# A change to a kernel

A Trainium2 kernel in raw Bass. Each change is traced through the code before it is run; then its result is given, and at the end why.

## The inputs

From the reference program:

~~~python
D_MODEL = 1024
BATCH = 1
SEQ = 256
DEPTH = 1
GRID_W = 64
CTX_LEN = 256
RET_HEADS = 8
RET_QK_DIM = 128
RET_V_DIM = 256
RET_QK = RET_HEADS * RET_QK_DIM
RET_V = RET_HEADS * RET_V_DIM
RET_CHUNK = 128
ROPE_BASE = 10000.0
CONV_DIM = D_MODEL
CONV_WIDTH = 31
N_BRANCHES = 2
N_GROUPS = 4
EXPERTS_PER_GROUP = 8
N_EXPERTS = N_GROUPS * EXPERTS_PER_GROUP
EXPERT_TOP_K = 2
EXPERT_FF = 512
LN_EPS = 1e-5
ALPHA = (2.0 * DEPTH) ** 0.25
BETA = (8.0 * DEPTH) ** -0.25
Q_OFF = 0
K_OFF = Q_OFF + RET_QK
V_OFF = K_OFF + RET_QK
G_OFF = V_OFF + RET_V
GLU_OFF = G_OFF + RET_V
GATE_OFF = GLU_OFF + 2 * CONV_DIM
IN_COLS = GATE_OFF + N_BRANCHES * D_MODEL
EPS = 1e-6
CHUNK = 128
GM_GROUPS = 8
GM_GROUP_DIM = 64
GM_WIDTH = GM_GROUPS * GM_GROUP_DIM
WINDOW = 128
Q_HEADS = 8
KV_HEADS = 2
Q_PER_KV = Q_HEADS // KV_HEADS
HEAD_DIM = 64
ATTN_WIDTH = Q_HEADS * HEAD_DIM
KV_WIDTH = KV_HEADS * HEAD_DIM
REL_BUCKETS = 32
REL_MAX_EXACT = REL_BUCKETS // 2
REL_MAX_DIST = 128
TOP_K = 2
def setup_inputs(seed=0):
    out = dict(first_inputs(seed))
    for name, value in second_inputs(seed + 1).items():
        if name != "x":
            out[name + "_2"] = value
    return out
def setup_inputs(seed=0):
    import zlib
    import numpy as np
    out = dict(_drawn_inputs(seed))
    spreads = {}
    factors = {'b_ada': 6.688,
     'b_in': 5.553,
     'conv_dw_b': 8.0,
     'conv_ln_g': 26.888,
     'conv_ln_b': 50.034,
     'b_conv_out': 39.945,
     'b_mix_out': 13.141,
     'b_router_grp': 23.813,
     'b_router_exp': 27.188,
     'ln2_b': 2.965,
     'attn_norm_g_2': 3.647,
     'gm_v_norm_g_2': 31.41,
     'gm_b_spatial_2': 20.75,
     'attn_sinks_2': 34.176,
     'router_group_b_2': 26.672,
     'router_expert_b_2': 31.264,
     'ln1_b': 3.247,
     'ffn_norm_g_2': 8.0,
     'router_group_w_2': 3.119,
     'router_expert_w_2': 3.538,
     'expert_w_gate_2': 2.738}
    for name, (base, spread) in spreads.items():
        noise = np.random.default_rng([zlib.crc32(name.encode()), seed]).standard_normal(out[name].shape)
        drawn = base * np.exp(spread * noise) if base else spread * noise
        out[name] = __import__('jax').numpy.asarray(drawn.astype(out[name].dtype))
    for name, factor in factors.items():
        out[name] = (out[name] * factor).astype(out[name].dtype)
    return out
~~~

## The kernel

This version passes the check below. Parts that the changes do not touch are left out, as marked.

~~~python
from contextlib import ExitStack
import numpy as np
import concourse.bass as bass
from concourse import mybir
F32 = mybir.dt.float32
ALU = mybir.AluOpType
ACT = mybir.ActivationFunctionType
AX = mybir.AxisListType
P = 128
D = 1024
L = 256
DT = D // P
LT = L // P
HEADS, DV = 8, 256
TAPS = 31
HALO = TAPS // 2
# ... lines 17 to 41 left out
    for kind in kinds:
# ... lines 43 to 67 left out
CCOLS, NC = columns(("ident", 128), ("ones", 128), ("pick", 9), ("cos", 256), ("sin", 256), ("dpos", 512),
# ... lines 69 to 76 left out
def make_jobs():
    jobs, loads, dense = [], [], 0
# ... lines 79 to 90 left out
    def experts(n):
        for e in range(EXPERTS[n] - 1):
            for q in range(3):
                jobs.append(dict(src=f"moe{n}", b=3 * e + q, kind="moe", half=0, w=len(loads), i=len(jobs)))
# ... lines 95 to 101 stand in the diff
    for n, (phase, parts) in enumerate(order):
        for src, count, kinds in parts:
            first = sum(x["src"] == src for x in loads)
# ... lines 105 to 111 stand in the diff
                    loads.append(dict(src=src, b=b, bay=3 if (src, b) == ("ret", 3) else bay_of(phase)))
        experts(n)
    last_of = {j["w"]: j["i"] for j in jobs}
    pieces = [w for w, x in enumerate(loads) if x["src"] == "piece"]
    last_of |= {w: last_of[pieces[-1]] for w in pieces}
    for w, x in enumerate(loads):
        before = [v for v in range(w) if loads[v]["bay"] == x["bay"]]
# ... lines 119 to 122 left out
def build(nc, a):
    jobs, J, loads, last_of = make_jobs()
    first_of_moe = [J[f"moe{n}", 0, 0] for n in range(2)]
    with ExitStack() as ctx:
# ... lines 127 to 136 left out
        uT = sb("uT", [P, DT, L])
        RA = sb("RA", [P, 2 * DT, L])
        KQ = sb("KQ", [P, 2 * DT, L])
        kT, qT = KQ[:, 0:DT, :], KQ[:, DT:2 * DT, :]
        Kc = sb("Kc", [P, DT, L])
        Vc = sb("Vc", [P, 2 * DT, L])
        V = sb("V", [P, 2 * DT, L])
        biasr = sb("biasr", [P, 2, 512])
        ZC = sb("ZC", [P, DT * (L + 2 * HALO) + DT * L])
        zpad = ZC[:, 0:DT * (L + 2 * HALO)].rearrange("p (a n) -> p a n", a=DT)
        conv = ZC[:, DT * (L + 2 * HALO):].rearrange("p (a n) -> p a n", a=DT)
        extra = sb("extra", [P, 7 * 512])
        small = sb("small", [P, 7, 1024])
        raw, Eqd, Eqb, Ddec, kw, Pc, Ph = (small[:, i, :].rearrange("p (a n) -> p a n", a=4) for i in range(7))
# ... lines 151 to 163 left out
        rs = sb("rs", [P, L])
        rt = biasr[:, :, :].rearrange("p a n -> p (a n)")
        def flat(t):
            return t[:, :, :].rearrange("p a n -> p (a n)")
# ... lines 168 to 180 left out
        dead = const[:, CCOLS["cos"]:CCOLS["cos"] + 2560]
# ... lines 182 to 187 left out
        ys, S = mw[:, 0:512], mw[:, 512:768]
# ... lines 189 to 218 left out
        ctxT, ucT = RA[:, 0:DT], RA[:, DT:2 * DT]
# ... lines 220 to 230 left out
        raw2 = rawf.rearrange("p (a n) -> p a n", a=LT)
        PP = [ctx.enter_context(nc.psum_tensor(f"PP{i}", [P, 4, L], F32)) for i in range(2)]
        MB = [ctx.enter_context(nc.psum_tensor(f"MB{i}", [P, 2, L], F32)) for i in range(4)]
        held = J["mix", 0, 0]["pair"]
        assert held == J["out2", 0, 0]["pair"]
        bank = [flat(PP[(held + i // 2) % 2])[:, 512 * (i % 2):512 * (i % 2 + 1)] for i in range(4)]
# ... lines 237 to 248 left out
        PPt = [p[:, :, :].rearrange("p a n -> p (a n)").rearrange("p (a n) -> p a n", a=LT) for p in PP]
# ... lines 250 to 257 left out
        ORDER, _ = columns(("key", 13), ("rank", 13), ("ids", 13), ("offs", 16), ("base", 16), ("cap", 16))
# ... lines 259 to 275 left out
        dve_own, act_own = sem("dve_own"), sem("act_own")
# ... lines 277 to 280 left out
        sums_made, seventh, seven_kept = sem("sums_made"), sem("seventh"), sem("seven_kept")
        bias_full = [sem("bias_full0"), sem("bias_full1")]
        dec_arg, dec_ready, eq_ready, sc_ps, p_sb, pc_sb, o_ps, o_kept = (sem(n) for n in (
            "dec_arg", "dec_ready", "eq_ready", "sc_ps", "p_sb", "pc_sb", "o_ps", "o_kept"))
        var_ready, std_ready, g_silu, ret_ready, ret_turned, ret_kept = (sem(n) for n in (
            "var_ready", "std_ready", "g_silu", "ret_ready", "ret_turned", "ret_kept"))
        mix_in = sem("mix_in")
        LN = {k: sem(f"ln_{k}") for k in ("in", "mean", "centred", "squared", "squares", "summed", "rooted", "divided", "out_a", "out_v")}
# ... lines 289 to 307 left out
        def out_wait(eng):
            ln_wait(eng, "out_a", 1)
            ln_wait(eng, "out_v", 1)
        def ln_say(eng, ins, step, value):
            ins.then_inc(LN[step], 1)
            ln_wait(eng, step, value)
        def w_wait(eng, w):
            eng.wait_ge(w_full[loads[w]["bay"]], (32 if loads[w]["bay"] >= 7 else 16) * (loads[w]["nth"] + 1))
        def tail_bays(n):
            return TAILS[f"moe{n}"]
        piece = [w for w, x in enumerate(loads) if x["src"] == "piece"]
# ... lines 319 to 336 stand in the diff
        bias_step = flat(sT)[:, 0:L]
        ret_halves = [[[retT[:, 8 * j + 4 * k:8 * j + 4 * k + 4, P * t:P * (t + 1)] for k in range(2)] for t in range(LT)] for j in range(2)]
        ret_homes = ([four(extra[:, 2048 + 512 * i:2560 + 512 * i]) for i in range(3)] + [four(dead[:, 2048:2560])] +
                     [four(flat(KQ)[:, 2048 + 512 * i:2560 + 512 * i]) for i in range(4)])
        ret_sums = [ret_homes[4 * j:4 * j + 4] for j in range(2)]
        ORDER_OF_SUMS = ([("u", q) for q in range(5)] + [("w", i, q) for i in range(G7) for q in range(5)] + [("s", q) for q in range(4)] +
                         [("w", i, q, 0) for i in range(G7, S7 + 2) for q in range(4)] +
# ... lines 344 to 350 stand in the diff
            src, b = SEVEN[i]
            return J[src, 2 * b + 1 if src == "ret" else b, 0]
        def seven_wait(eng, i, p):
            if p == 6:
                eng.wait_ge(job_done, seven_job(i)["i"] + 1)
# ... lines 356 to 373 stand in the diff
            eng.wait_ge(job_done, j["i"] + 1)
        class Own:
# ... lines 376 to 390 left out
        def _(sp):
            expert = [None]
            def load(w):
                x = loads[w]
                if x["prev"] is not None:
                    sp.wait_ge(job_done, last_of[x["prev"]] + 1)
                s = a["w_" + x["src"]]
                bay = bays[x["bay"]]
                block = s[x["b"]]
                if x["src"] == "moe1" and x["b"] >= 3 * FIXED:
                    step = x["b"] // 3
                    if x["b"] % 3 == 0:
                        if step == FIXED:
                            sp.wait_ge(moe[1]["items_ready"], 2)
                        expert[0] = sp.value_load(tab[0:1, 40 + step:41 + step], min_val=0, max_val=EXPERTS[1] - 1)
                    block = s[bass.ds(3 * expert[0] + x["b"] % 3, 1)].rearrange("a p n -> p (a n)")
                if x["bay"] >= 7:
                    sp.dma_start(bay[0], block[:, 0:bay[2]]).then_inc(w_full[x["bay"]], 16)
                    sp.dma_start(bay[1], block[:, bay[2]:BLK]).then_inc(w_full[x["bay"]], 16)
                    return
                sp.dma_start(bay[:, 0:s.shape[2]], block).then_inc(w_full[x["bay"]], 16)
            PARTS = (("wg_full", None, "gate_done"), ("wu_full", "wu_rest", "up_done"), ("wd_full", "wd_rest", "down_done"))
            def last_experts(n):
# ... lines 414 to 418 left out
                sp.wait_ge(job_done, max(last_of[w] for w in range(end) if loads[w]["bay"] in own) + 1)
# ... lines 420 to 449 left out
            load(9)
            job_wait(sp, J["glu", 2, 0])
            sp.dma_start(ctxT, a["ctxT"]).then_inc(ld_c, 16)
            for w in range(10, at[0]):
# ... lines 454 to 462 stand in the diff
                    job_wait(sp, J["ret", 3, 0])
                elif loads[w]["bay"] == 5:
                    sp.wait_ge(ret_turned, 6)
                elif loads[w]["bay"] == 6:
                    job_wait(sp, J["cout", 1, 0])
# ... lines 468 to 478 left out
            for w in range(at[2], at[3]):
                bay = loads[w]["bay"] if w <= at[2] + SPARE else None
                if bay == 7:
                    job_wait(sp, J["gates2", 3, 0])
                elif bay == 3:
                    sp.wait_ge(b2["b_ps"], 2)
                elif bay == 6:
                    job_wait(sp, J["pa", 0, 1])
                elif bay == 5:
                    job_wait(sp, J["out2", 1, 0])
# ... lines 489 to 498 left out
        def _(pool):
# ... lines 500 to 506 left out
            job_wait(pool, J["glu", 0, 0])
# ... lines 508 to 510 left out
            for n in range(14):
                if n >= 2:
                    pool.wait_ge(seven_kept, 7 * (n + 1))
                pool.dma_start(biasr[:, n % 2, :], a["bias_rows"][:, n * 512:(n + 1) * 512].partition_broadcast(P)
                               ).then_inc(bias_full[n % 2], 16)
            job_wait(pool, J["moe0", SPARE_USES[-1], 0])
# ... lines 517 to 525 left out
            job_wait(pool, J["gates2", 3, 0])
# ... lines 527 to 532 left out
        def _(act):
# ... lines 534 to 549 left out
            for b in range(4):
                j = J["glu", b, 0]
                job_wait(act, j)
                act.wait_ge(ld_vec, 16)
                if b >= 2:
                    kept = J["glu", b - 2, 0]
                    act.wait_ge(pair_free[kept["pair"]], kept["use"] + 1)
# ... lines 557 to 563 left out
            def raw_copy(r, src, b, bias):
                j = J[src, b, 0]
                job_wait(act, j)
                if r:
                    act.wait_ge(rope_done, r)
                else:
                    last = J["glu", 3, 0]
                    act.wait_ge(pair_free[last["pair"]], last["use"] + 1)
# ... lines 572 to 581 left out
            for b in range(2):
                act.wait_ge(seven_kept, 7 * (b + 1))
# ... lines 584 to 625 left out
            for b in range(4):
# ... lines 627 to 630 left out
                act.wait_ge(seven_kept, 7 * (G7 + b + 1))
                nc.scalar.activation(gate_raw[b % 2], gate_raw[b % 2], ACT.Silu).then_inc(g_silu, 1)
# ... lines 633 to 635 left out
            for b in range(4):
                act.wait_ge(seven_kept, 7 * (S7 + b + 1))
                gate = gates_t[:, :, 512 * b:512 * (b + 1)]
                nc.scalar.activation(gate, gate, ACT.Sigmoid).then_inc(g_silu, 1)
            for half in range(2):
                ln_wait(act, "centred", half + 1)
                h = slice(4 * half, 4 * half + 4)
                nc.scalar.activation(SQ1[:, h, :], conv[:, h, :], ACT.Square).then_inc(LN["squared"], 1)
            nc.scalar.activation(warm, cst("eps", 1), ACT.Sqrt)
            ln_wait(act, "summed", 1)
            nc.scalar.activation(rs[:, :], MB[1][:, 0, :], ACT.Sqrt, bias=cst("eps", 2)[:, 0:1]).then_inc(LN["rooted"], 1)
# ... lines 647 to 656 left out
            def route_and_experts(n):
# ... lines 658 to 724 left out
                job_wait(act, J[f"moe{n}", 0, 0])
# ... lines 726 to 736 left out
                for k in range(E - 1):
                    if k:
                        job_wait(act, J[f"moe{n}", 3 * k, 0])
# ... lines 740 to 762 left out
                    for nth, (w, kind, _) in enumerate(steps[k + 1] if k + 2 < E else [(WINDOWS[n], "M", 0)]):
                        place = 32 + k + 1 if nth else k + 1
                        at = act.value_load(tab[0:1, place:place + 1], min_val=0, max_val=512)
                        if nth == 0:
# ... lines 767 to 770 left out
                            job_wait(act, J[f"moe{n}", 3 * k + 1, 0])
# ... lines 772 to 811 left out
            nc.scalar.activation(rs[:, :], MB[3][:, 0, :], ACT.Sqrt, bias=cst("eps", 2)[:, 1:2]).then_inc(n2["rooted"], 1)
            def copy_job(src, out, func, b=0, **kw):
                j = J[src, b, 0]
                job_wait(act, j)
# ... lines 816 to 821 left out
            nc.scalar.activation(rs[:, 0:2], rs[:, 0:2], ACT.Sqrt).then_inc(b2["vstd"], 1)
            j = J["kv2", 0, 0]
            job_wait(act, j)
# ... lines 825 to 842 left out
            nc.scalar.activation(Kct[:, 1, 512:1024], acc[1][1], ACT.Copy, scale=r_("rd")[:, 1:2]).then_inc(fin["scaled"], 1)
            act.wait_ge(fin["scaled"], 2)
# ... lines 845 to 851 stand in the diff
                W, out, kind = W_of(j), PP[j["pair"]], j["kind"]
                if kind == "ada":
                    for k in range(DT):
                        at, late = 32 * (k % 4), j["b"] - 4
                        ins = pe.matmul(out[at:at + 32, 0:2, :].rearrange("p a n -> p (a n)"), sT[:, k, 8 - late:40 - late],
                                        W[:, k * 512:(k + 1) * 512], start=k < 4 and late == 0, stop=k >= 4 and late == 7,
                                        tile_position=(0, at))
                elif kind in ("cm8", "cm8c", "cm4"):
                    K = {"cm4": 4}.get(kind, 8)
                    X = {"cm8": {"mix": m_first, "out2": mT, "u2": yT}.get(j["src"], uT), "cm8c": ucT,
                         "cm4": {"pa": conv[:, 4:8], "pb": Eqd}.get(j["src"])}[kind]
                    width = 4096 // K
                    order = (0, 2, 1, 3) if between is not None else range(4)
                    for nth, c in enumerate(order):
                        at = c * P + (512 * j["half"] if K == 4 else 0)
                        for k in range(K):
                            ins = pe.matmul(out[:, c, :], W[:, k * width + at:k * width + at + P], X[:, k, :],
                                            start=k == 0, stop=k == K - 1)
                            if between is not None and nth == 3 and k == 4:
                                between(4)
                        if between is not None:
# ... lines 873 to 882 stand in the diff
                                            stop=k == DT - 1)
                elif kind == "kv":
                    for k in range(DT):
                        pe.matmul(out[:, 0, :], W[:, k * 256:k * 256 + P], uT[:, k, :], start=k == 0, stop=k == DT - 1)
                    for t in range(LT):
                        for k in range(DT):
                            ins = pe.matmul(out[:, 2, t * P:(t + 1) * P], uT[:, k, t * P:(t + 1) * P],
                                            W[:, k * 256 + P:(k + 1) * 256], start=k == 0, stop=k == DT - 1)
                if between is None:
                    ins.then_inc(job_done, 1)
# ... lines 893 to 895 left out
            def deep_job(j, X, ahead_of):
                W, out = W_of(j), PP[j["pair"]]
                if j["use"]:
                    pe.wait_ge(pair_free[j["pair"]], j["use"])
# ... lines 900 to 906 left out
            def first_ada(b):
                j = J["ada", b, 0]
                w_wait(pe, j["w"])
# ... lines 910 to 920 left out
            def glu_piece(q, b, part=(0, 1)):
                if b == 0:
                    w_wait(pe, piece[q])
# ... lines 924 to 963 left out
            pe.matmul(flat(MB[0])[0:QH, 0:384], rel, hot, start=True, stop=True).then_inc(b2["relb_ps"], 1)
# ... lines 965 to 967 left out
            def seven_products(i):
                B11, _, _, B22 = quarters(i)
                made = len(u_sums) + 5 * i
                for p, (x, q, y, sums) in enumerate(((u_sums[0], None, B11, 1), (u_sums[1], None, B22, 2), (lat1, 0, None, made + 1),
# ... lines 972 to 974 left out
                    if p == 0:
                        w_wait(pe, seven_job(i)["w"])
                    pe.wait_ge(sums_made, sums)
                    if n >= 4:
                        pe.wait_ge(seven_kept, n - 3)
                    if y is None:
                        y = sum_at(i, q)
                    for t in range(LT):
                        for k in range(4):
                            if SEVEN[i][0] == "k":
                                ins = pe.matmul(MB[(n + 2) % 4][:, t, :], y[:, k, t * P:(t + 1) * P], x[:, k, :], start=k == 0, stop=k == 3)
                            else:
                                ins = pe.matmul(MB[(n + 2) % 4][:, t, :], x[:, k, t * P:(t + 1) * P], y[:, k, :], start=k == 0, stop=k == 3)
# ... lines 988 to 1011 stand in the diff
                            y = sum_at(i, WEIGHTS_OF[p], j)
                        for k in range(4):
                            ins = pe.matmul(gate_bank(7 * (i - G7) + p), x[:, k, :], y[:, k, :], start=j == 0 and k == 0,
                                            stop=j == parts[-1] and k == 3)
                        if p == 6:
# ... lines 1017 to 1022 stand in the diff
                    pe.wait_ge(pc_sb, h)
                else:
                    pe.wait_ge(rope_done, 4)
                    pe.wait_ge(seven_kept, 40)
# ... lines 1027 to 1030 left out
            def mix_head(h):
# ... lines 1032 to 1035 left out
                else:
                    pe.wait_ge(seven_kept, 42)
# ... lines 1038 to 1068 left out
                    pe.matmul(spare[:, 0:P], ident, ones, start=True, stop=True)
            def mean_of_sums(ready, out, done):
# ... lines 1071 to 1080 stand in the diff
                for k in range(4 * half, 4 * half + 4):
# ... lines 1082 to 1090 stand in the diff
                first = J[src, 0, 0]
                def half_ready(v):
                    if v == 1:
                        w_wait(pe, first["w"])
                    pe.wait_ge(*((ret_kept, 4 + v) if n == 0 else (b2["m_ready"], v)))
# ... lines 1096 to 1101 stand in the diff
                    pe.matmul(MB[0][:, 0, 0:72], ones, wsum, start=True, stop=True).then_inc(sums_ps, 1)
                j, raw_at = J[src, 1, 0], PP[J[src, 0, 0]["pair"]]
# ... lines 1104 to 1114 left out
                def between(nth):
# ... lines 1116 to 1145 left out
            def route_and_experts(n):
# ... lines 1147 to 1261 left out
                for k in range(E - 1):
# ... lines 1263 to 1265 left out
                    w_wait(pe, jg["w"])
# ... lines 1267 to 1280 left out
                    w_wait(pe, ju["w"])
# ... lines 1282 to 1313 left out
                    w_wait(pe, jd["w"])
# ... lines 1315 to 1382 left out
            w_wait(pe, J["u2", 0, 0]["w"])
# ... lines 1384 to 1395 left out
            def attn_scores(qb):
                if qb:
                    pe.wait_ge(b2["b_ready"], 1)
                else:
                    j = J["kv2", 0, 0]
                    pe.wait_ge(pair_free[j["pair"]], j["use"] + 1)
# ... lines 1402 to 1444 left out
        def _(dve):
# ... lines 1446 to 1448 left out
            def evac(j, ins):
                say(dve, ins, pair_free[j["pair"]], j["use"] + 1)
            dve.wait_ge(ld_c, 16)
            def modulation(b):
                dve.wait_ge(ada_turned, b + 1)
                halves = lambda x: x.rearrange("p (s t) -> p s t", s=2)
# ... lines 1455 to 1484 left out
            for b in range(4):
                job_wait(dve, J["ada", b, 0])
# ... lines 1487 to 1508 left out
            def convolve(first, last):
                for step in range(first, min(last, DT * TAPS)):
# ... lines 1511 to 1514 left out
                    else:
                        ins = V_.scalar_tensor_tensor(conv[:, t, :], zpad[:, t, k:k + L], tap, conv[:, t, :], ALU.mult, ALU.add)
                    if step < DT * TAPS - 1:
# ... lines 1518 to 1524 stand in the diff
                j = J["glu", b, 0]
                dve.wait_ge(sig_ready, b + 1)
# ... lines 1527 to 1543 left out
            def with_bias(j, n, dst):
                job_wait(dve, j)
                dve.wait_ge(bias_full[n % 2], 16 * (n // 2 + 1))
                evac(j, V_.tensor_tensor(dst, PPt[j["pair"]], biasr[:, n % 2, :].unsqueeze(1).to_broadcast([P, LT, 512]), ALU.add))
# ... lines 1548 to 1551 left out
            for out, x, y, op in zip(u_sums, (ctx1, lat1, lat1, ctx1, lat2), (ctx2, lat2, ctx2, lat1, ctx2),
                                     (ALU.add, ALU.add, ALU.add, ALU.subtract, ALU.subtract)):
                V_.tensor_tensor(out, x, y, op).then_inc(sums_made, 1)
            def add_weights(i, q):
                if q == 0:
                    w_wait(dve, seven_job(i)["w"])
                if i == 1 and q >= 3:
                    dve.wait_ge(seventh, q)
                B11, B12, B21, B22 = quarters(i)
                x, y, op = ((B12, B22, ALU.subtract), (B21, B11, ALU.subtract), (B11, B22, ALU.add), (B11, B12, ALU.add),
                            (B21, B22, ALU.add))[q]
                V_.tensor_tensor(sum_at(i, q), x, y, op).then_inc(sums_made, 1)
# ... lines 1564 to 1575 left out
            def add_product(i, p):
# ... lines 1577 to 1588 left out
                if p < 2:
                    if src == "v":
                        dve.wait_ge(bias_full[b % 2], 16 * (b // 2 + 1))
# ... lines 1592 to 1598 left out
            def taps(n):
                tap_at[0] += n
                convolve(tap_at[0] - n, tap_at[0])
            taps(22)
            for i in range(G7):
                for p in range(7):
                    add_product(i, p)
                    if p > 1 and i + 1 < G7:
                        add_weights(i + 1, p - 2)
# ... lines 1608 to 1614 stand in the diff
            def stats(h):
                dve.wait_ge(o_kept, h + 1)
# ... lines 1617 to 1619 left out
                for t in range(LT):
                    ins = V_.bn_aggr(mv[:, t, h, :], bst[:, t, 0:6])
# ... lines 1622 to 1627 stand in the diff
                q = 2 * (h % 2)
                if h >= 2:
# ... lines 1630 to 1632 left out
                V_.scalar_tensor_tensor(Pc[:, q:q + 2, :], MB[0][:, :, :], KSCALE, Eqd[:, q:q + 2, :], ALU.mult, ALU.mult
                                        ).then_inc(pc_sb, 1)
# ... lines 1635 to 1641 stand in the diff
                    context_decay(h + 2)
                if 1 <= h <= 4:
                    x, y, op = TOK[h - 1]
                    dve.wait_ge(sums_made, MADE["s", h - 1] - 1)
# ... lines 1646 to 1661 stand in the diff
            say(dve, V_.tensor_scalar(rstd[:, :].rearrange("p (t h) -> p t h", t=LT), mv[:, :, :, 1], LN_EPS, None, ALU.add),
                var_ready, 1)
# ... lines 1664 to 1667 left out
            def gate_ret(b):
                dve.wait_ge(g_silu, b + 1)
                o = On[:, :, b * 512:(b + 1) * 512]
                say(dve, V_.tensor_tensor(o, o, gate_raw[b % 2], ALU.mult), ret_ready, b + 1)
# ... lines 1672 to 1680 stand in the diff
                    V_.tensor_tensor(bias_step, bias[1], bias[0], ALU.subtract)
                seven_wait(dve, i, p)
                if p == 0:
                    ins = V_.tensor_copy(o11, M) if src == "ret" else V_.tensor_tensor(o11, M, bias[0], ALU.add)
                elif p == 2:
                    link(V_.tensor_copy(o22, M) if src == "ret" else V_.tensor_tensor(o22, M, bias_step, ALU.add))
                    ins = V_.tensor_tensor(o12, o21, o22, ALU.add)
                elif p == 3:
                    link(V_.tensor_tensor(o21, o21, M, ALU.add))
                    ins = V_.tensor_tensor(o22, o22, o21, ALU.add)
                else:
                    into, x = {1: (o21, o11), 4: (o11, o11), 5: (o12, o12), 6: (o21, o21)}[p]
                    ins = V_.tensor_tensor(into, x, M, ALU.add)
                say(dve, ins, seven_kept, 7 * i + p + 1)
            def ret_token_sum(j, q):
# ... lines 1696 to 1698 left out
                if q in (1, 3):
                    dve.wait_ge(sums_made, MADE["r", j, q // 3])
                x, y, op = ((a21, a22, ALU.add), (ret_sums[j][0], a11, ALU.subtract), (a11, a21, ALU.subtract), (a12, ret_sums[j][1], ALU.subtract))[q]
                V_.tensor_tensor(ret_sums[j][q], x, y, op).then_inc(sums_made, 1)
            for b in range(4):
                for p in range(7):
                    add_token_product(G7 + b, p)
                    if p == 1 and b:
                        gate_ret(b - 1)
# ... lines 1708 to 1714 stand in the diff
                    add_token_product(S7 + b, p)
                    if b < 3 and 2 <= p < 6:
                        weight_sum(S7 + b + 1, p - 2)
# ... lines 1718 to 1729 left out
            def centre():
                ln_wait(dve, "mean", 1)
# ... lines 1732 to 1735 left out
            def add_squares():
                ln_wait(dve, "squared", 2)
                V_.tensor_reduce(rs[:, :], SQ1[:, :, :].rearrange("p k n -> p n k"), AX.X, ALU.add).then_inc(LN["squares"], 1)
# ... lines 1739 to 1750 left out
            for p in range(7):
                add_token_product(R7, p)
                if p == 0:
# ... lines 1754 to 1779 stand in the diff
                say(dve, V_.tensor_tensor(m, m, raw2, ALU.add), mix_in, b + 1)
            def fold_router(n):
# ... lines 1782 to 1804 left out
            def keep_tile(n, src, t):
# ... lines 1806 to 1808 left out
                else:
                    job_wait(dve, j)
# ... lines 1811 to 1816 left out
                if t % 4 == 3:
                    dve.wait_ge(m["tile_in"], 8 * n + t + 1)
                    dve.sem_inc(pair_free[j["pair"]], 1)
# ... lines 1820 to 1839 left out
            def route(n):
# ... lines 1841 to 1843 left out
                mean = t2("mean", 2)
# ... lines 1845 to 1864 left out
                if n == 0:
                    V_.scalar_tensor_tensor(r_("nm"), mean[:, :, 0], -1.0, r_("rd"), ALU.mult, ALU.mult).then_inc(m["rs_ready"], 1)
# ... lines 1867 to 2028 left out
                def linked(ins, k, step):
                    ins.then_inc(m["step"], 1)
                    stepped[0] += 1
                    dve.wait_ge(m["step"], k * 3 + step if k is not None else stepped[0])
# ... lines 2033 to 2037 left out
                job_wait(dve, J[f"moe{n}", 1, 0])
# ... lines 2039 to 2094 left out
                for k in range(E - 1):
                    if k:
                        job_wait(dve, J[f"moe{n}", 3 * k + 1, 0])
# ... lines 2098 to 2105 left out
                    job_wait(dve, J[f"moe{n}", 3 * k + 2, 0])
# ... lines 2107 to 2143 left out
                if n == 0:
                    link(V_.reciprocal(r_("rd"), r_("rd")))
                    V_.scalar_tensor_tensor(r_("nm"), mean[:, :, 0], -1.0, r_("rd"), ALU.mult, ALU.mult).then_inc(n2["centre"], 1)
                    for g in range(2):
                        V_.tensor_scalar(Kct[:, 1, g * 512:(g + 1) * 512], acc[1][g], mean[:, 1, 0:1], r_("rd")[:, 1:2],
                                         ALU.subtract, ALU.mult).then_inc(n2["rows_v"], 1)
# ... lines 2150 to 2184 left out
            ins = V_.tensor_tensor(gu, PP[j["pair"]][:, :, :], rs4, ALU.mult)
            ins.then_inc(n2["u2_scaled"], 1)
            dve.wait_ge(n2["u2_scaled"], 1)
            dve.sem_inc(pair_free[j["pair"]], 1)
# ... lines 2189 to 2241 left out
                        evac(j, V_.tensor_tensor(mT[:, 4 * half:4 * half + 4, :], PP[j["pair"]][:, :, :],
                                                 gT[:, 4 * half:4 * half + 4, :], ALU.mult))
# ... lines 2244 to 2251 left out
                evac(j, V_.tensor_tensor(raw[:, :, :], PP[j["pair"]][:, :, :], gT[:, 8 + 4 * half:12 + 4 * half, :], ALU.mult))
# ... lines 2253 to 2260 left out
def tiles(x):
# ... lines 2262 to 2303 left out
def layout(i):
# ... lines 2305 to 2308 left out
    q, k, v, g, za, zb, gates = (slice(cut[n], cut[n + 1]) for n in range(7))
# ... lines 2310 to 2319 left out
    taps = i["conv_dw"][0].reshape(TAPS, DT, P).transpose(2, 1, 0).reshape(P, -1)
# ... lines 2321 to 2367 left out
~~~

## The check

Each version is built for the chip and then run in the instruction-level simulator with its race detector on. The run must end, and the outputs must be finite and agree with the reference within bounds. A version can fail by a data race, a semaphore race, a deadlock, NaN or inf, wrong values, a read of memory that it has not written, or a refusal by the build. The simulator fills memory that was never written with NaN and refuses most reads of bytes that still belong to an earlier tile.

## Change 1, to the kernel above

~~~diff
--- before.py
+++ after.py
@@ -95,7 +95,7 @@
                 loads.append(dict(src=f"moe{n}", b=3 * e + q, bay=bay_of(f"moe{n}")))
     order = (("mix1", (("ada", 4, ["ada"]), ("piece", PIECES, []), ("glu", 4, ["cm8"]), ("q", 2, ["cm8"]),
                        ("k", 2, ["seven"]), ("v", 4, ["seven"]), ("ada", 8, ["ada"]), ("g", 4, ["seven"]), ("gates", 4, ["seven"]),
-                       ("ret", 4, ["ret"]), ("cout", 2, ["tm8"]), ("mix", 2, ["cm8"]))),
+                       ("ret", 4, ["ret"]), ("cout", 2, ["seven"]), ("mix", 2, ["cm8"]))),
              ("mix2", (("u2", 1, ["cm8"]), ("v2", 1, ["tm8"]), ("q2", 1, ["cm8"]), ("kv2", 1, ["kv"]),
                        ("gates2", 4, ["cm8"]), ("pa", 1, ["cm4", "cm4"]), ("pb", 1, ["cm4", "cm4"]),
                        ("out2", 2, ["cm8"]))))
@@ -105,7 +105,7 @@
             for b in range(first, first + count):
                 for half, kind in enumerate(kinds):
                     jobs.append(dict(src=src, b=b, kind=kind, half=half, w=len(loads), i=len(jobs), pair=dense % 2, use=dense // 2))
-                    dense += (src != "ada" or b == 11) and (src, b) != ("glu", 2) and src not in ("k", "v", "g", "gates", "ret")
+                    dense += (src != "ada" or b == 11) and (src, b) != ("glu", 2) and src not in ("k", "v", "g", "gates", "ret", "cout")
                     if src == "glu" and b < 3:
                         jobs[-1]["w"] -= 1
                 if src != "glu" or b == 3:
@@ -319,18 +319,22 @@
         def glu_at(b, c):
             return MB[2 + c // 2][:, c % 2, :] if b == 2 else PP[J["glu", b, 0]["pair"]][:, c, :]
         SEVEN = ([("k", b) for b in range(2)] + [("v", b) for b in range(4)] + [("g", b) for b in range(4)] +
-                 [("gates", b) for b in range(4)] + [("ret", b) for b in range(2)])
-        G7, S7, R7 = 6, 10, 14
+                 [("gates", b) for b in range(4)] + [("ret", b) for b in range(2)] + [("cout", b) for b in range(2)])
+        G7, S7, R7, C7 = 6, 10, 14, 16
         gate_raw = [small[:, i, :].rearrange("p (a n) -> p a n", a=LT) for i in range(2)]
         halves = [[uT[:, 4 * k:4 * k + 4, P * t:P * (t + 1)] for k in range(2)] for t in range(LT)]
         four = lambda x: x.rearrange("p (a n) -> p a n", a=4)
         tok_sums = [four(extra[:, 512 * q:512 * (q + 1)]) for q in range(4)]
         of_half = lambda t, half: four(flat(t)[:, half * 2048:half * 2048 + 1024])
         of_rest = lambda t, half: four(flat(t)[:, half * 2048 + 1024:(half + 1) * 2048])
-        g_sums = [[kw, of_half(V, 0), of_half(V, 1), Kc[:, 0:4, :]], [of_rest(V, 0), of_rest(V, 1), KQ[:, 0:4, :], KQ[:, 4:8, :]]]
+        g_sums = [[kw, Kc[:, 0:4, :], Kc[:, 4:8, :], of_half(V, 0)], [of_rest(V, 0), of_rest(V, 1), KQ[:, 0:4, :], KQ[:, 4:8, :]]]
         s_sums = [[Eqb, Ddec, Pc, Ph], [kw, Kc[:, 0:4, :], Kc[:, 4:8, :], Eqd]]
         r_sums = [[[Eqb, Ddec], [Pc, Ph], [raw, four(dead[:, 0:1024])], [four(dead[:, 1024:2048]), four(extra[:, 0:1024])]],
                   [[kw, Eqd], [four(extra[:, 1024:2048]), uT[:, 0:4, :]], [uT[:, 4:8, :], raw], [Pc, Ph]]]
+        c_sums = [[four(dead[:, 0:1024]), four(dead[:, 1024:2048]), four(extra[:, 0:1024]), Eqb],
+                  [kw, Eqd, four(extra[:, 1024:2048]), Ddec]]
+        conv_halves = [[conv[:, 4 * k:4 * k + 4, P * t:P * (t + 1)] for k in range(2)] for t in range(LT)]
+        conv_sums = [four(flat(uT)[:, 512 * q:512 * (q + 1)]) for q in range(4)]
         gates_t = flat(V).rearrange("p (a n) -> p a n", a=LT)
         m_rows = flat(kT).rearrange("p (a n) -> p a n", a=LT)
         m_first, SQ1 = Kc, Kc
@@ -344,7 +348,8 @@
                          [("r", 0, 0), ("r", 1, 0)] + [("w", S7 + 2, q, 0) for q in range(4)] +
                          [("r", 0, 1), ("r", 1, 1), ("r", 0, 2)] + [("w", S7 + 3, q, 0) for q in range(4)] +
                          [("w", R7, 0, 0), ("w", R7, 1, 0), ("r", 1, 2), ("r", 0, 3), ("r", 1, 3), ("w", R7, 0, 1), ("w", R7, 1, 1)] +
-                         [("w", R7, q, j) for q in (2, 3) for j in range(2)] + [("w", R7 + 1, q, j) for q in range(4) for j in range(2)])
+                         [("w", R7, q, j) for q in (2, 3) for j in range(2)] + [("w", R7 + 1, q, j) for q in range(4) for j in range(2)] +
+                         [("w", C7, q, 0) for q in range(4)] + [("c", q) for q in range(4)] + [("w", C7 + 1, q, 0) for q in range(4)])
         MADE = {x: n + 1 for n, x in enumerate(ORDER_OF_SUMS)}
         WEIGHTS_OF, TOKENS_OF = (None, 1, 0, 2, None, None, 3), (None, 1, 0, 2, None, 3, None)
         def seven_job(i):
@@ -356,18 +361,20 @@
             else:
                 eng.wait_ge(seventh, 6 * i + p + 1)
         def block_of(i, j=0):
-            return J["ret", 2 * SEVEN[i][1] + j, 0] if i >= R7 else seven_job(i)
+            return J["ret", 2 * SEVEN[i][1] + j, 0] if R7 <= i < C7 else seven_job(i)
         def quarters(i, j=0):
             W = bays[loads[block_of(i, j)["w"]]["bay"]].rearrange("p (k n) -> p k n", n=512)
             return W[:, 0:4, 0:256], W[:, 0:4, 256:512], W[:, 4:8, 0:256], W[:, 4:8, 256:512]
         def sum_at(i, q, j=0):
+            if i >= C7:
+                return c_sums[i - C7][q]
             if i >= R7:
                 return r_sums[i - R7][q][j]
             if i >= G7:
                 return (s_sums if i >= S7 else g_sums)[i % 2][q]
             return w_sums[q] if i >= 2 else k_sums[(5 * i + q) % 8]
         def gate_bank(n):
-            x = 1 - J["cout", 0, 0]["pair"]
+            x = J["mix", 0, 0]["pair"]
             return PP[x if n % 4 < 2 else 1 - x][:, 2 * (n % 2), :]
         lat1, lat2, ctx1, ctx2 = uT[:, 0:4, :], uT[:, 4:8, :], ucT[:, 0:4, :], ucT[:, 4:8, :]
         def job_wait(eng, j):
@@ -454,9 +461,11 @@
                 if w == 12:
                     sp.dma_start(wr[0][:, :, :], a["wr0"]).then_inc(ld_wr, 16)
                     sp.dma_start(wr[1][:, :, :], a["wr1"]).then_inc(ld_wr, 16)
-                if (loads[w]["src"], loads[w]["b"]) == ("ret", 3):
+                if (loads[w]["src"], loads[w]["b"]) == ("ret", 2):
                     sp.wait_ge(ret_turned, 4)
-                load(w)
+                    load(w + 1)
+                if (loads[w]["src"], loads[w]["b"]) != ("ret", 3):
+                    load(w)
             for n in FIRST_MOE0:
                 w = at[0] + n
                 if loads[w]["bay"] == 4:
@@ -845,7 +854,7 @@
             act.dma_start(a["out"][1, :, 512:1024], Kct[:, 1, 512:1024]).then_inc(out_done, 16)
         @block.tensor
         def _(pe):
-            def job(j, tiles=None, between=None, at_half=None):
+            def job(j, tiles=None, between=None):
                 w_wait(pe, j["w"])
                 if j["use"]:
                     pe.wait_ge(pair_free[j["pair"]], j["use"])
@@ -873,10 +882,8 @@
                             ins.then_inc(tiles if nth < 3 else job_done, 1)
                             between(nth)
                 elif kind in ("tm8", "tm8c"):
-                    X = conv if j["src"] == "cout" else uT
+                    X = ucT if kind == "tm8c" else uT
                     for t in range(LT):
-                        if t and at_half is not None:
-                            at_half()
                         for k in range(DT):
                             ins = pe.matmul(out[:, 2 * t:2 * t + 2, :].rearrange("p a n -> p (a n)"),
                                             X[:, k, t * P:(t + 1) * P], W[:, k * 512:(k + 1) * 512], start=k == 0,
@@ -988,24 +995,24 @@
                     ins.then_inc(job_done if p == 6 else seventh, 1)
             for i in range(G7):
                 seven_products(i)
-            def token_products(i):
-                parts = range(2) if i >= R7 else range(1)
+            def token_products(i, behind={}):
+                parts = range(2) if R7 <= i < C7 else range(1)
                 for p in range(7):
                     n = 7 * i + p
                     if i == G7 and p in (0, 2):
-                        j = J["cout", 1 - p // 2, 0]
+                        j = J["mix", p // 2, 0]
                         pe.wait_ge(pair_free[j["pair"]], j["use"])
                     elif n >= 7 * G7 + 4:
                         pe.wait_ge(seven_kept, n - 3)
                     for j in parts:
                         if p == 0:
                             w_wait(pe, block_of(i, j)["w"])
-                        (a11, a12), (a21, a22) = ret_halves[j] if i >= R7 else halves
+                        (a11, a12), (a21, a22) = conv_halves if i >= C7 else ret_halves[j] if i >= R7 else halves
                         B11, B12, B21, B22 = quarters(i, j)
-                        made = ret_sums[j] if i >= R7 else tok_sums
+                        made = conv_sums if i >= C7 else ret_sums[j] if i >= R7 else tok_sums
                         x, y = {0: (a11, B11), 4: (a12, B21), 5: (None, B22), 6: (a22, None)}.get(p, (None, None))
                         if x is None:
-                            pe.wait_ge(sums_made, MADE[("r", j, TOKENS_OF[p]) if i >= R7 else ("s", TOKENS_OF[p])])
+                            pe.wait_ge(sums_made, MADE[("c", TOKENS_OF[p]) if i >= C7 else ("r", j, TOKENS_OF[p]) if i >= R7 else ("s", TOKENS_OF[p])])
                             x = made[TOKENS_OF[p]]
                         if y is None:
                             pe.wait_ge(sums_made, MADE["w", i, WEIGHTS_OF[p], j])
@@ -1017,6 +1024,8 @@
                             ins.then_inc(job_done, 1)
                     if p < 6:
                         ins.then_inc(seventh, 1)
+                    if p in behind:
+                        behind[p]()
             def scores(h):
                 if h:
                     pe.wait_ge(p_sb, h)
@@ -1071,10 +1080,8 @@
                 ln_wait(pe, ready, 1)
                 pe.matmul(out[:, 0, :], ones, rs[:, :], start=True, stop=True).then_inc(LN[done], 1)
             pe.wait_ge(ret_kept, 4)
-            mean_of_sums("in", MB[0], "mean")
-            token_products(R7)
-            mean_of_sums("squares", MB[1], "summed")
-            token_products(R7 + 1)
+            token_products(R7, {4: lambda: mean_of_sums("in", MB[0], "mean")})
+            token_products(R7 + 1, {2: lambda: mean_of_sums("squares", MB[1], "summed")})
             out_wait(pe)
             def turn_mixed(half):
                 pe.wait_ge(mix_in, half + 1)
@@ -1082,9 +1089,8 @@
                     for t in range(LT):
                         ins = pe.transpose(MB[k // 2][:, k % 2, t * P:(t + 1) * P], m_rows[:, t, k * P:(k + 1) * P], ident)
                 ins.then_inc(ret_turned, 1)
-            pe.wait_ge(seven_kept, 7 * len(SEVEN))
-            job(J["cout", 0, 0])
-            job(J["cout", 1, 0], at_half=lambda: turn_mixed(0))
+            token_products(C7)
+            token_products(C7 + 1, {3: lambda: turn_mixed(0)})
             def last_projection(n, src):
                 m, E = moe[n], EXPERTS[n]
                 cols = GROUPS + E
@@ -1096,6 +1102,7 @@
                 ahead = {0: lambda: half_ready(1), 4: lambda: half_ready(2)}
                 if n == 0:
                     ahead[3] = lambda: turn_mixed(1)
+                    pe.wait_ge(seven_kept, 7 * len(SEVEN) - 2)
                 deep_job(first, m_first if n == 0 else mT, ahead)
                 if n == 0:
                     pe.wait_ge(m["wr_ready"], 1)
@@ -1518,7 +1525,8 @@
                         own.follow(ins)
                     else:
                         link(ins)
-                        ln_say(dve, V_.tensor_reduce(rs[:, :], conv.rearrange("p k n -> p n k"), AX.X, ALU.add), "in", 1)
+            def add_taps():
+                ln_say(dve, V_.tensor_reduce(rs[:, :], conv.rearrange("p k n -> p n k"), AX.X, ALU.add), "in", 1)
             dve.wait_ge(zeroed, 4)
             tap_at = [0]
             for b in range(4):
@@ -1608,7 +1616,7 @@
                     if (i, p) in ((0, 3), (1, 3), (2, 3)):
                         rope(i + 1)
                     else:
-                        taps(12 if (i, p) == (1, 1) else (2, 2, 2, 2, 2, 4)[i] if (i, p) != (5, 6) else 0)
+                        taps(19 if (i, p) == (1, 1) else 4 if (i, p) in ((0, 0), (0, 1)) else (2, 2, 2, 2, 2, 4)[i] if (i, p) != (5, 6) else 0)
                 if i in (2, 3):
                     for h in range(2):
                         (decay, context_decay)[i - 2](h)
@@ -1622,6 +1630,14 @@
                 link(ins)
             (a11, a12), (a21, a22) = halves
             TOK = ((a21, a22, ALU.add), (tok_sums[0], a11, ALU.subtract), (a11, a21, ALU.subtract), (a12, tok_sums[1], ALU.subtract))
+            def weight_sum(i, q, j=0):
+                if q == 0:
+                    w_wait(dve, block_of(i, j)["w"])
+                B11, B12, B21, B22 = quarters(i, j)
+                x, y = ((B12, B11), (B22, sum_at(i, 0, j)), (B22, B12), (B21, sum_at(i, 1, j)))[q]
+                if q in (1, 3):
+                    dve.wait_ge(sums_made, MADE["w", i, q // 2, j])
+                V_.tensor_tensor(sum_at(i, q, j), x, y, ALU.subtract).then_inc(sums_made, 1)
             for h in range(HEADS):
                 dve.wait_ge(dec_ready, h + 1)
                 dve.wait_ge(sc_ps, h + 1)
@@ -1635,7 +1651,11 @@
                 if h + 2 < HEADS:
                     dve.wait_ge(p_sb, h + 1)
                     decay(h + 2)
-                taps(5 if h < 7 else 0)
+                if h < 7:
+                    taps(5)
+                else:
+                    for q in range(3):
+                        weight_sum(G7, q)
                 if h:
                     stats(h - 1)
                 if h + 2 < HEADS:
@@ -1646,16 +1666,7 @@
                     V_.tensor_tensor(tok_sums[h - 1], x, y, op).then_inc(sums_made, 1)
             job_wait(dve, J["ada", 11, 0])
             say(dve, V_.tensor_copy(adaR[:, 0, :], PPt[J["ada", 11, 0]["pair"]][:, 0, :]), ada_kept, 5)
-            def weight_sum(i, q, j=0):
-                if q == 0:
-                    w_wait(dve, block_of(i, j)["w"])
-                B11, B12, B21, B22 = quarters(i, j)
-                x, y = ((B12, B11), (B22, sum_at(i, 0, j)), (B22, B12), (B21, sum_at(i, 1, j)))[q]
-                if q in (1, 3):
-                    dve.wait_ge(sums_made, MADE["w", i, q // 2, j])
-                V_.tensor_tensor(sum_at(i, q, j), x, y, ALU.subtract).then_inc(sums_made, 1)
-            for q in range(4):
-                weight_sum(G7, q)
+            weight_sum(G7, 3)
             late_modulation()
             taps(10)
             stats(HEADS - 1)
@@ -1672,9 +1683,10 @@
             def add_token_product(i, p):
                 src, b = SEVEN[i]
                 M = gate_bank(7 * (i - G7) + p)
-                out = {"g": gate_raw[b % 2], "gates": gates_t[:, :, 512 * b:512 * (b + 1)], "ret": m_rows[:, :, 512 * (b % 2):512 * (b % 2 + 1)]}[src]
+                out = {"g": gate_raw[b % 2], "gates": gates_t[:, :, 512 * b:512 * (b + 1)], "ret": m_rows[:, :, 512 * (b % 2):512 * (b % 2 + 1)],
+                       "cout": raw2}[src]
                 (o11, o12), (o21, o22) = ([out[:, t, 256 * half:256 * (half + 1)] for half in range(2)] for t in range(LT))
-                row_n = 4 + i - G7
+                row_n = 12 + b if src == "cout" else 4 + i - G7
                 bias = [biasr[:, row_n % 2, 256 * half:256 * (half + 1)] for half in range(2)]
                 if p == 0 and src != "ret":
                     dve.wait_ge(bias_full[row_n % 2], 16 * (row_n // 2 + 1))
@@ -1708,7 +1720,7 @@
                     elif 2 <= p < 6:
                         weight_sum(G7 + b + 1, p - 2)
                     else:
-                        taps(3 if b == 0 and p < 2 else 2 if p == 0 else 4)
+                        taps(2 if b == 0 and p < 2 else 1 if p == 0 else 2)
             gate_ret(3)
             for b in range(4):
                 for p in range(7):
@@ -1754,26 +1766,44 @@
                     weight_sum(R7, 2, 1)
                     weight_sum(R7, 3, 0)
                     weight_sum(R7, 3, 1)
+                elif p in (1, 3, 4):
+                    for j in range(2):
+                        weight_sum(R7 + 1, {1: 0, 3: 1, 4: 2}[p], j)
+                elif p == 2:
+                    add_taps()
+                elif p == 5:
                     centre()
-                elif p < 5:
-                    weight_sum(R7 + 1, p - 1, 0)
-                    if p == 2:
-                        add_squares()
-                    weight_sum(R7 + 1, p - 1, 1)
+                else:
+                    for j in range(2):
+                        weight_sum(R7 + 1, 3, j)
             gate_mixed(0)
             for p in range(7):
                 add_token_product(R7 + 1, p)
-                if p == 1:
+                if p == 0:
+                    add_squares()
+                elif p == 2:
                     divide()
+                elif p == 3:
+                    for q in range(4):
+                        weight_sum(C7, q)
             gate_mixed(1)
+            def conv_token_sum(q):
+                (a11, a12), (a21, a22) = conv_halves
+                if q in (1, 3):
+                    dve.wait_ge(sums_made, MADE["c", q // 3])
+                x, y, op = ((a21, a22, ALU.add), (conv_sums[0], a11, ALU.subtract), (a11, a21, ALU.subtract), (a12, conv_sums[1], ALU.subtract))[q]
+                V_.tensor_tensor(conv_sums[q], x, y, op).then_inc(sums_made, 1)
+            out_wait(dve)
+            for q in range(4):
+                conv_token_sum(q)
             for t in range(DT):
                 ins = V_.tensor_scalar(hT[:, t, :], hT[:, t, :], ALPHA, fold[:, 4, t:t + 1], ALU.mult, ALU.add)
             link(ins)
             for b in range(2):
-                j = J["cout", b, 0]
-                job_wait(dve, j)
-                dve.wait_ge(bias_full[b], 16 * 7)
-                evac(j, V_.tensor_tensor(raw2, PPt[j["pair"]], biasr[:, b, :].unsqueeze(1).to_broadcast([P, LT, 512]), ALU.add))
+                for p in range(7):
+                    add_token_product(C7 + b, p)
+                    if b == 0 and 2 <= p < 6:
+                        weight_sum(C7 + 1, p - 2)
                 dve.wait_ge(g_silu, 8)
                 link(V_.tensor_tensor(raw2, raw2, gates_t[:, :, 1024 + 512 * b:1024 + 512 * (b + 1)], ALU.mult))
                 m = m_rows[:, :, 512 * b:512 * (b + 1)]
~~~

### Trace

1. Hunks in order.
 - `order`: cout becomes kind "seven".
 - `dense`: cout no longer takes a PP pair or use.
 - `SEVEN` grows to 18 entries, with C7=16. `g_sums[0]` is permuted. `c_sums`, `conv_halves` and `conv_sums` are new.
 - `ORDER_OF_SUMS` gains twelve keys. `block_of`, `sum_at` and `gate_bank` change.
 - SP loads ret 3 before ret 2.
 - PE `job` loses `at_half`. `token_products` gains cout and `behind`. `mean_of_sums` and `turn_mixed(0)` move into it. A seven_kept wait precedes mix 0.
 - DVE: `add_taps` is split out, tap counts change, G7 weight sums move into head 7, R7 work is rearranged, and cout is evacuated through `add_token_product`.

2. Pairs. Dense order near the change is q 1 (d-1), ada 11 (d), formerly cout 0 and 1 (d+1, d+2), then mix. Mix 0 is now d+1 and mix 1 is d+2. A shift of two keeps every parity, so `held` and its assert against out2 stand. Two evacs disappear together with two uses, so pair_free counts match.

3. Product banks. `gate_bank(0)` now lies in the mix 0 pair, and the guard at p=0 is `J["mix", p // 2, 0]`, which is mix 0. p=2 uses the other pair, the one ada 11 held, and waits for mix 1's use. Bank and guard agree. The first two products no longer wait for ada 11's evacuation; they lie in the other pair. Where the late ada transposes land is left out.

4. End of the products. For i=17, n-42 is 77..83. p=3 and p=4 (80, 81) lie in the held pair; p=5 and p=6 lie in the other. p=4 is kept at 7*17+5=124, and the new wait is `7 * len(SEVEN) - 2` = 124, so mix 0 may overwrite the held pair. Mix 1 overwrites the other pair. Before it, `ahead[3]` runs `turn_mixed(1)`, which waits for mix_in 2, said after all of cout 1 is kept (126). Closed.

5. Sum numbering. DVE makes "s" at h=1..4, then w G7 q=0..2 at h=7 and q=3 after the loop: the listed order. In R7, p=0 makes R7 q=2 for j=1 and q=3 for both j. p=1,3,4,6 make R7+1 q=0,1,2,3 for both j. R7+1 p=3 makes C7 q=0..3. Then come c 0..3, then C7+1 q=0..3 at p=2..5 of cout 0. This equals `ORDER_OF_SUMS`. `MADE["c", q // 3]` gives keys 0 and 1, both present, and `MADE["w", 16, q // 2, 0]` is present.

6. Memory of the cout sums.
 - C7 sums are written after the DVE has kept R7+1 p=3. `dead[0:1024]` was last read by R7 p=3, `dead[1024:2048]` and `extra[0:1024]` by R7 p=6, and Eqb by R7 p=2. All are complete, since `seven_wait` for later products has passed.
 - C7+1 writes kw and Eqd (read at R7+1 p=2), `extra[1024:2048]` (R7+1 p=1) and Ddec (R7 p=2). Closed.
 - `conv_sums` are four 512-wide pieces of uT. uT's last readers are R7+1 p=1 and p=3, and they are written after R7+1 p=6 is kept. Each piece viewed by four is [P,4,128], matching a conv half.

7. R7+1 sums against R7 readers. q=2 writes raw at DVE step p=4, after R7 p=3 read it. q=3 writes Pc and Ph at p=6; R7 p=1 read them. Cout writes `raw2`; if that is the raw slab, its last reader, R7+1 p=3, is done.

8. LN and deadlock. After R7 p=4, PE waits for "in", made by the DVE after keeping p=2, which needs only products already issued. `centre` at p=5 waits for that mean. "squares" comes at R7+1 p=0 and PE wants it after p=2; `divide` follows at p=2. No cycle appears. The later `out_wait(dve)` needs ACT's output, fed by `divide`, and the PE waits for it too.

9. `turn_mixed(0)` after C7+1 p=3 waits for mix_in 1, said after cout 0 is kept and gated. The DVE needs no PE work beyond C7 p=6 for that. It writes MB[0] and MB[1], last read by `centre` and ACT's Sqrt before `out_wait`. Closed.

10. Bias rows. `row_n = 12 + b` gives slots 0 and 1 and a wait of 16*7. Pool fills row 12 after seven_kept 91, when row 10's user (i=12) is done, and row 13 after 98. `bias[0]` and `bias_step`, both [P,256], each meet one [P,256] PSUM product, so there is one PSUM input in each of these VectorE instructions, which the Trainium skill's PSUM page allows.

11. Weight bays. DVE now reads cout weights, yet SP releases a bay on job_done. PE's p=6 increments job_done after waiting for weight sum 3, the last, so DVE's reads precede it. Conv is also read by DVE sums that PE waits for, so the release of bay 6 on cout 1 covers them.

12. SP swap. Ret 3 goes to bay 3 after ret_turned 4, then ret 2 loads. Neither is needed before R7+1, while ret_turned 4 belongs to work before R7. Per-bay order changes only if ret 2 also sat in bay 3; the explicit `bay=3 if` suggests not, though `bay_of` is left out.

13. Head 7 sums write kw, Kc[0:4] and Kc[4:8]. Does PE still read Kc? The DVE has waited for sc_ps 8; if context scores are the Kc reader, as the context product from MB[0] suggests, they are finished. The score operands are left out. The permutation moves `of_half(V, 0)` to q=3, after the ada 11 wait, where V was first written before. The remaining use of kw is left out.

14. Taps must total 8*31=248.
 - Old printed count: 22+98 (12+22+12+14+14+24), +35, +10, +28 = 193.
 - New: 22+109, +35, +10. The g loop gives b=0 2+2+2 and three times 1+2, 15 in all, total 191.

 So the left-out lines must supply 57 where 55 sufficed. `min(last, DT * TAPS)` allows overshoot, so slack is possible, but the printed lines do not show it. A shortage would leave conv two taps short and give wrong values.

15. Completion for `add_taps`. It runs at R7 p=2; the last tap calls `link(ins)`, so conv is settled if step 247 was reached. `raw2`'s last write in cout is said on seven_kept before the gate multiply.

16. Weighing. No certain fault is found: counts, banks, sum order and buffer lifetimes agree. The riskiest new access is the mix 0 overwrite of the held pair, closed by `pe.wait_ge(seven_kept, 7 * len(SEVEN) - 2)`. What remains is the two-tap shortfall if the unseen lines have no slack (F), then a race over the early kw/Kc writes or the freed bank order (B). The forecast is a pass.

Verdict before the run: it passes the check (chance of passing: 70 in 100).

### Result

The version passed the check. It also gave the right result on a Trainium2 chip.

## Why change 1 passed

A near version failed with a data race:

~~~text
PsumBankConflict: PSUM bank conflict (core 0): PE WRITE(PP0) and the earlier DVE READ(PP0) both use PSUM bank 0, partitions 0-31, and nothing orders them: the earlier instruction is DVE instruction #711 and engine PE is only synchronized with DVE instructions through #710.
Prior Instruction I-9742 : DVE TensorTensor wait:S[seventh]>=106 out=[dt.float32@small_set+512:[[7168, 128], [1, 256]]] in=[dt.float32@small_set+512:[[7168, 128], [1, 256]], dt.float32@PP0_set:[[1024, 128], [1, 256]]] op=AluOpType.add  update:S[dve_own]++1
[cut]
~~~

From that version to this one:

~~~diff
--- before.py
+++ after.py
@@ -1103,4 +1103,5 @@
                 if n == 0:
                     ahead[3] = lambda: turn_mixed(1)
+                    pe.wait_ge(seven_kept, 7 * len(SEVEN) - 2)
                 deep_job(first, m_first if n == 0 else mT, ahead)
                 if n == 0:
~~~

The easiest place to break was the handover of the held PP pair from cout 1 to mix 0. Cout products no longer take a `pair_free` count, so `deep_job`'s wait on `pair_free` says nothing about them.

For i=17, `gate_bank` gets 77 to 83. Products p=3 and p=4 (80 and 81) lie in the mix 0 pair. In `token_products`, PE's last wait on `seven_kept` is at p=6, for `n - 3` = 122, which is p=2 kept. `pe.wait_ge(seven_kept, 7 * len(SEVEN) - 2)` asks for 124, which is p=4 kept.

The near version lacks only that line. Its message fits exactly: `S[seventh]>=106` is 6*17+3+1, so p=3. The instruction named is the first, linked add of that step, `V_.tensor_tensor(o21, o21, M, ALU.add)`, reading bank 0 of PP0; the second add of p=3 reads no PSUM. PE was synchronized through #710, likely p=2's last write.

The rule comes from the message and the Trainium skill's PSUM page: two engines on one bank and quadrant must be ordered. Formerly `pe.wait_ge(seven_kept, 7 * len(SEVEN))` ahead of the cout jobs gave the order for the last `ret` products, and `pair_free` gave it for cout's own. Mix 1's pair is covered by `turn_mixed(1)`, waiting for mix_in 2.

The trace in hindsight. The forecast was right. Step 4 decided it: it recounted banks 80 and 81 and the value 124, and the near version's run confirms it. Two side remarks are false, without bearing on the verdict. Steps 1 and 13 call the change to `g_sums[0]` a permutation, but `of_half(V, 1)` is dropped and `Kc[:, 4:8, :]` is new. Step 12 says that neither ret 2 nor ret 3 is needed before R7+1, but the DVE waits for both at R7 p=1, in `weight_sum(R7 + 1, ...)`.

The tap totals recount to 193 and 191. Step 14's doubt about the left-out lines is settled in the pass's favour: 57 taps must be supplied there. Step 7's supposition that `raw2` is the raw slab is borne out by the message's `small_set+512`. Steps 12 and 13 rested on left-out lines (`bay_of`, the score operands, other uses of kw); the run shows no fault there. The race over early kw and Kc writes, named second in step 16, is not in the passing version.

To carry over. When a job stops using a buffer-pair counter but still writes the same PSUM banks, list which of its last products lie in the next user's pair, and check that an explicit wait covers the last of their reads.
